# A change to a kernel

A Trainium2 kernel in Tile. Each change is traced through the code before it is run; then its result is given, and at the end why.

## The inputs

From the reference program:

~~~python
D_MODEL = 1024
BATCH = 1
SEQ = 2048
DEPTH = 1
HEAD_DIM = 64
NSA_HEADS = 8
NSA_KV_HEADS = 2
NSA_GROUP = NSA_HEADS // NSA_KV_HEADS
SWA_HEADS = 8
SWA_KV_HEADS = 2
SWA_GROUP = SWA_HEADS // SWA_KV_HEADS
NSA_WIDTH = NSA_HEADS * HEAD_DIM
SWA_WIDTH = SWA_HEADS * HEAD_DIM
NSA_KV_WIDTH = NSA_KV_HEADS * HEAD_DIM
SWA_KV_WIDTH = SWA_KV_HEADS * HEAD_DIM
CMP_LEN = 32
CMP_STRIDE = 16
CMP_HIDDEN = 256
SLC_LEN = 64
SLC_TOPK = 8
NSA_WINDOW = 256
SLC_QUERY_CHUNK = 64
SWA_WINDOW = 128
BAND_BLOCK = 128
N_GROUPS = 4
EXPERTS_PER_GROUP = 8
N_EXPERTS = N_GROUPS * EXPERTS_PER_GROUP
EXPERT_TOPK = 2
EXPERT_FF = 256
MOE_BLOCK = 128
IN_SIZES = (NSA_WIDTH, NSA_KV_WIDTH, NSA_KV_WIDTH, NSA_KV_WIDTH, NSA_KV_WIDTH, NSA_KV_WIDTH, NSA_KV_WIDTH,
            3 * NSA_HEADS, SWA_WIDTH, SWA_KV_WIDTH, SWA_KV_WIDTH, 2 * D_MODEL)
IN_WIDTH = sum(IN_SIZES)
RMS_EPS = 1e-6
NEG_INF = -1e30
FORCE_SCORE = 1e9
kernel_name = "hybrid_nsa_swa_sinks_hier_moe"
def setup_inputs(seed: int = 0) -> dict:
    key = jax.random.key(seed)
    ks = jax.random.split(key, 24)
    f32 = jnp.float32
    L = DEPTH
    d = HEAD_DIM
    def nrm(k, shape, scale):
        return jax.random.normal(k, shape, f32) * scale
    return {
        "x": nrm(ks[0], (BATCH, SEQ, D_MODEL), 1.0),
        "norm_mix_g": 1.0 + nrm(ks[1], (L, D_MODEL), 0.02),
        "w_in": nrm(ks[2], (L, D_MODEL, IN_WIDTH), D_MODEL ** -0.5),
        "cmp_pos_k": nrm(ks[3], (L, CMP_LEN, d), 0.1),
        "cmp_w1_k": nrm(ks[4], (L, CMP_LEN * d, CMP_HIDDEN), (CMP_LEN * d) ** -0.5),
        "cmp_w2_k": nrm(ks[5], (L, CMP_HIDDEN, d), CMP_HIDDEN ** -0.5),
        "cmp_pos_v": nrm(ks[6], (L, CMP_LEN, d), 0.1),
        "cmp_w1_v": nrm(ks[7], (L, CMP_LEN * d, CMP_HIDDEN), (CMP_LEN * d) ** -0.5),
        "cmp_w2_v": nrm(ks[8], (L, CMP_HIDDEN, d), CMP_HIDDEN ** -0.5),
        "sinks": nrm(ks[9], (L, SWA_HEADS), 0.5),
        "w_a": nrm(ks[10], (L, NSA_WIDTH, D_MODEL), NSA_WIDTH ** -0.5),
        "w_b": nrm(ks[11], (L, SWA_WIDTH, D_MODEL), SWA_WIDTH ** -0.5),
        "w_o": nrm(ks[12], (L, D_MODEL, D_MODEL), D_MODEL ** -0.5),
        "norm_ffn_g": 1.0 + nrm(ks[13], (L, D_MODEL), 0.02),
        "w_group": nrm(ks[14], (L, D_MODEL, N_GROUPS), D_MODEL ** -0.5),
        "b_group": nrm(ks[15], (L, N_GROUPS), 0.01),
        "w_expert": nrm(ks[16], (L, D_MODEL, N_EXPERTS), D_MODEL ** -0.5),
        "b_expert": nrm(ks[17], (L, N_EXPERTS), 0.01),
        "w_gate_e": nrm(ks[18], (L, N_EXPERTS, D_MODEL, EXPERT_FF), D_MODEL ** -0.5),
        "w_up_e": nrm(ks[19], (L, N_EXPERTS, D_MODEL, EXPERT_FF), D_MODEL ** -0.5),
        "w_down_e": nrm(ks[20], (L, N_EXPERTS, EXPERT_FF, D_MODEL), EXPERT_FF ** -0.5),
        "norm_final_g": 1.0 + nrm(ks[21], (D_MODEL,), 0.02),
    }
def setup_inputs(seed=0):
    import zlib
    import numpy as np
    out = dict(_drawn_inputs(seed))
    spreads = {}
    factors = {'norm_mix_g': 3.059,
     'cmp_pos_k': 6.895,
     'b_group': 64.0,
     'b_expert': 18.37,
     'norm_final_g': 7.54,
     'cmp_pos_v': 4.593,
     'sinks': 8.0,
     'norm_ffn_g': 4.681}
    for name, (base, spread) in spreads.items():
        noise = np.random.default_rng([zlib.crc32(name.encode()), seed]).standard_normal(out[name].shape)
        drawn = base * np.exp(spread * noise) if base else spread * noise
        out[name] = jnp.asarray(drawn.astype(out[name].dtype))
    for name, factor in factors.items():
        out[name] = (out[name] * factor).astype(out[name].dtype)
    return out
~~~

## The kernel

This version passes the check below. Parts that the changes do not touch are left out, as marked.

~~~python
from bisect import insort
from collections import deque
from contextlib import ExitStack
import heapq
import numpy as np
import concourse.bass as bass
import concourse.tile as tile
from concourse import mybir
from concourse.masks import make_identity
F32 = mybir.dt.float32
F32R = mybir.dt.float32r
BF = mybir.dt.bfloat16
# ... lines 13 to 19 left out
S = 2048
D = 1024
# ... lines 22 to 30 left out
    def op(self, eng, cost, *deps):
        s = max([self.t[eng], self.t["T"] if eng != "T" else 0.0] + [d + HOP for d in deps])
        self.t[eng] = s + cost
        return s + cost
    def dma(self, mb, n=1):
# ... lines 36 to 92 left out
    def give(self, t):
        self.f.append(t + HOP)
        if self.parent is not None:
            self.parent.give(t)
class Core:
    def __init__(self, tc, ctx):
        self.tc, self.nc, self.W = tc, tc.nc, Weave()
        nc = tc.nc
        self.V, self.A, self.G, self.T, self.dma = nc.vector, nc.scalar, nc.gpsimd, nc.tensor, nc.sync.dma_start
        self.cp = ctx.enter_context(tc.tile_pool(name="const", bufs=1))
        self.dp = ctx.enter_context(tc.tile_pool(name="dram", bufs=1, space=DRAM))
        self.ps = ctx.enter_context(tc.tile_pool(name="psum", bufs=8, space=PSUM))
        self.banks = Ring(8)
        self.ident = self.cp.tile([128, 128], F32, name="ident")
# ... lines 107 to 112 left out
        return self.ps.tile([128, 512], dt, name="bank")
    def pool(self, name, bufs=1, side=None):
# ... lines 115 to 117 left out
    def keep(self, name, bufs=1, side=None):
# ... lines 119 to 131 left out
        self.A.copy(out=hi, in_=src)
        self.V.tensor_tensor(out=lo, in0=src, in1=hi.bitcast(F32), op=ALU.subtract)
    def apart(self, hi, lo, src, t, n, done, pool_ok=False):
        W = self.W
        self.A.copy(out=hi, in_=src)
# ... lines 137 to 143 left out
    def mm3(self, out, wh, wl, xh, xl, first, last, **kw):
        mm = self.T.matmul
        mm(out, lhsT=wh, rhs=xh, start=first, stop=False, **kw)
        mm(out, lhsT=wh, rhs=xl, start=False, stop=False, **kw)
        mm(out, lhsT=wl, rhs=xh, start=False, stop=last, **kw)
    def rsqrt(self, r, v, pool, tag):
        V = self.V
# ... lines 151 to 159 left out
        V.tensor_scalar(k, v.bitcast(I32), 1, None, op0=ALU.logical_shift_right)
# ... lines 161 to 163 left out
        V.tensor_tensor(out=r, in0=r, in1=t, op=ALU.mult)
        square()
        V.tensor_scalar(u, t, 0.375, -1.25, op0=ALU.mult, op1=ALU.add)
        V.tensor_tensor(out=u, in0=u, in1=t, op=ALU.mult)
        V.scalar_tensor_tensor(out=r, in0=u, scalar=1.875, in1=r, op0=ALU.add, op1=ALU.mult)
# ... lines 169 to 188 left out
class Columns:
    def __init__(self, K, ctx, w_in):
        self.K, self.w_in = K, w_in
        tc = K.tc
        self.hp = ctx.enter_context(tc.tile_pool(name="fh", bufs=1, side="right"))
        self.wp = ctx.enter_context(tc.tile_pool(name="fw", bufs=2, side="right"))
        self.H, self.tok = {}, {}
        self.w, self.raws = {}, deque()
        self.rawR, self.wR = Ring(2), Ring(2)
    def tiles(self):
        return [[self.hp.tile([128, 4, 512], F32R, name=f"fh{w}{f}") for f in range(2)] for w in "hl"]
    def fetch(self, key, c0, pool=None):
        K, W = self.K, self.K.W
# ... lines 202 to 206 left out
        def done(t):
# ... lines 208 to 212 left out
        K, W = self.K, self.K.W
        W.spawn((0,), self.splitter(len(seq)))
        for key, c0 in seq:
# ... lines 216 to 221 left out
    def splitter(self, n):
        K = self.K
        for _ in range(n):
            yield lambda: max(self.raws[0][2], self.wR.ready()) if self.raws and self.wR.f else NEVER
            key, raw, t = self.raws.popleft()
            self.wR.take()
            wh, wl = [self.wp.tile([128, 8, 128], F32R, name=n) for n in ("fwh", "fwl")]
            def done(t, key=key, wh=wh, wl=wl):
# ... lines 230 to 232 left out
    def column(self, key, ch, ring, out, last=False, hook=None):
        K, W = self.K, self.K.W
# ... lines 235 to 254 left out
def projections(K, F, x, norm_g, w_v, consts, tables, done):
    nc, tc, W, sc, dma = K.nc, K.tc, K.W, K.sc, K.dma
    V, A, T = K.V, K.A, K.T
    hp, close_h = K.pool("hT")
# ... lines 259 to 265 left out
    gb = gp.tile([128, D], F32, name="gb")
# ... lines 267 to 272 left out
    def xpair(n):
# ... lines 274 to 277 left out
        def square(j):
# ... lines 279 to 282 left out
            if not left[0]:
                W.later(t, lambda: norm() if ch == 0 or whole(ch - 1) else waiting.append(norm))
        def norm():
# ... lines 286 to 289 left out
            for j in range(2):
                V.scalar_tensor_tensor(xt[:, j], xt[:, j], rs[:, j:j + 1], gb, op0=ALU.mult, op1=ALU.mult)
                ready[j] = W.op("V", 1.13)
        for j in range(2):
            dma(xt[:, j], x[n * 256 + j * 128:n * 256 + j * 128 + 128, :])
            W.later(W.dma(0.52), lambda j=j: square(j))
            if n + j == 0:
                dma(gb, spread_row(norm_g, D))
        for j in range(2):
            qs = slice(n % 2 * 256 + j * 128, n % 2 * 256 + j * 128 + 128)
            for f in range(2):
# ... lines 301 to 303 left out
                for k in range(4):
                    kk = f * 4 + k
                    T.transpose(ps[:, k, :], xt[:, j, kk * 128:(kk + 1) * 128], K.ident)
                def there(tt, f=f):
# ... lines 308 to 312 left out
                    if parts[ch, f] == 4:
                        F.tok[ch, f] = tt
# ... lines 315 to 326 left out
    def k_out(kd):
        def out(ch, ps, t):
            a = sp.tile([128, 512], F32R, name="sh")
            b = sp.tile([128, 512], F32R, name="sl")
            def put(t):
                psR.give(t)
                for gi in range(2):
                    for w, s in enumerate((b, a)):
# ... lines 335 to 338 left out
    def q_out(gg, h0):
        def out(ch, ps, t):
# ... lines 341 to 343 left out
            def second():
# ... lines 345 to 347 left out
                for j in range(2):
                    for w, s in enumerate((a, b)):
# ... lines 350 to 363 left out
    def keys():
        heads = [(sc["k"][0], 768), (sc["k"][1], 1024), (sc["k"][2], 1816)]
        for n, (kd, c0) in enumerate(heads):
# ... lines 367 to 370 left out
            F.fetch(("k", n), c0, wx if n == 2 else None)
        for ch in range(4):
            for n, (kd, c0) in enumerate(heads):
                yield from F.column(("k", n), ch, psR, k_out(kd))
# ... lines 375 to 380 left out
    vw = 408
    def values():
        wv, close_v = K.pool("w1v", bufs=1)
        vws = {}
        def load(c):
            raw = wv.tile([128, 2, vw], F32, name="vraw", bufs=2)
            wh = wv.tile([128, 2, vw], F32R, name=f"vwh{c}")
            wl = wv.tile([128, 2, vw], F32R, name=f"vwl{c}")
            dma(raw, w_v[c])
            def done(t):
# ... lines 391 to 394 left out
            W.later(t, lambda: K.apart(wh, wl, raw, t, 816, done))
# ... lines 396 to 399 left out
        gate = {}
        def gates(ch, t, vt, tv):
            yield lambda: max(tv + HOP, gate[ch][1].ready() if t == 0 else 0.0)
            if t == 0:
                gate[ch][1].take()
                gate[ch][0] = K.bank()
            pg = gate[ch][0]
            T.transpose(pg[0:24, t * 128:t * 128 + 128], vt[:, 256:280], K.ident)
            tt = W.op("T", 0.1)
            if t == 3:
                gs = sp.tile([24, 512], F32, name="sg")
                A.activation(gs, pg[0:24], AF.Sigmoid)
                gate[ch][1].give(W.op("A", 0.5, tt))
                dma(sc["gate"][:, ch * 512:(ch + 1) * 512], gs)
        for ch in range(4):
            gate[ch] = [None, tmR]
            for t in range(4):
                ts = slice(t * 128, t * 128 + 128)
                for k in range(8):
                    yield lambda: (max(F.tok.get((ch, k // 4), NEVER), vws[k // 2][2], 0.0 if k else psR.ready()) + HOP
# ... lines 420 to 424 left out
                    K.mm3(ps[:, :vw], F.H[ch][0][k // 4][:, k % 4, ts], F.H[ch][1][k // 4][:, k % 4, ts],
# ... lines 426 to 428 left out
                A.copy(out=vt[:, :vw], in_=ps[:, :vw])
# ... lines 430 to 437 left out
        for n, (key, c0) in enumerate(seq):
# ... lines 439 to 441 left out
            for ch in range(4):
                yield from F.column(key, ch, psR, out, last=ch == 3)
# ... lines 444 to 446 left out
        done()
    seq = [(("c", 0), 512), (("c", 1), 640)]
    outs = [c_out(sc["c"][0]), c_out(sc["c"][1])]
    for c in list(range(4, 8)) + list(range(4)):
        seq.append((("q", c), (0 if c < 4 else 1304) + (c % 4) * 128))
        outs.append(q_out(c // 2, (c % 2) * 2))
# ... lines 453 to 457 left out
def merge_gates(K, F, order, finished, attended):
    W, sc, dma = K.W, K.sc, K.dma
    ring = K.ring(2)
    stores = []
    def run():
        for i, ch in enumerate(order):
            fresh = [[None] * 2 for _ in range(2)]
            def hook(k, t):
                if k % 4 == 3 and i < 3:
                    f, nc = k // 4, order[i + 1]
                    for w in range(2):
                        fresh[w][f] = F.hp.tile([128, 4, 512], F32R, name=f"fh{'hl'[w]}{f}")
# ... lines 470 to 472 left out
                    F.tok[nc, f] = t
            def out(ch, ps, t):
                def put(c=c):
# ... lines 476 to 481 left out
                    stores.append(t)
                    finished(ch, t)
                W.later(max([t] + stores[-3:-2]), put)
            for c in range(16):
                if i == 3 and c == 16 - KEPT and not attended():
                    yield lambda: 0.0 if attended() else NEVER
                yield from F.column(("m", i, c), ch, ring, out, last=True, hook=hook if c == 15 else None)
    W.spawn((9,), run())
def scratch(dp):
# ... lines 491 to 495 left out
    sc["gate"] = dp.tile([24, S], F32, name="gate")
# ... lines 497 to 501 left out
    sc["x2"] = dp.tile([S, D], F32, name="x2")
    sc["h2"] = dp.tile([S, D], F32, name="h2")
    sc["list"] = [dp.tile([NE * CAP, 2], F32, name=f"list{a}") for a in range(4)]
    return sc
NEG = -1e30
# ... lines 507 to 513 stand in the diff
    v = np.float32(v)
    m, e = np.frexp(np.float64(v))
    hi = np.float32(np.ldexp(np.round(m * 4096) / 4096, e))
    return float(hi), float(np.float32(v - hi))
def slopes():
    s = (2.0 ** (-8.0 * np.arange(1, 17) / 16)).astype(np.float32)
    return s[:8], s[8:]
def compress(K, pos, w1, w2, kc, vc, ring, done):
    nc, tc, W, sc = K.nc, K.tc, K.W, K.sc
    with ExitStack() as ctx:
        wp = ctx.enter_context(tc.tile_pool(name="cw", bufs=1))
        xp = ctx.enter_context(tc.tile_pool(name="cx", bufs=1))
        bp = ctx.enter_context(tc.tile_pool(name="cb", bufs=2))
        for kv in range(2):
# ... lines 528 to 534 left out
            def chunk(c):
                raw = wp.tile([128, 256], F32, name="craw", bufs=2)
                wh = wp.tile([128, 256], F32R, name="cwh", bufs=3)
                wl = wp.tile([128, 256], F32R, name="cwl", bufs=3)
# ... lines 539 to 546 left out
            w2t = wp.tile([128, 2, 128], F32, name="cw2")
            for b in range(2):
                nc.sync.dma_start(w2t[:, :, b * 64:b * 64 + 64], w2[kv].rearrange("(f p) d -> p f d", p=128))
            pt = wp.tile([128, 16], F32, name="cpos")
# ... lines 551 to 574 left out
            for r in range(16):
# ... lines 576 to 580 left out
                for f in range(2):
                    fs = slice(f * 128, f * 128 + 128)
                    K.mm3(ph[:, f], wh[:, fs], wl[:, fs], xh, xl, r == 0 and f == 0, r == 15 and f == 1,
                          skip_group_check=True)
# ... lines 585 to 594 left out
            if kv == 0:
# ... lines 596 to 599 left out
                for gi in range(2):
                    kb, ka = kc[gi]
                    nc.scalar.copy(out=kb[0:64, :], in_=ps[0:64, gi, :])
                    nc.scalar.copy(out=ka[64:128, :], in_=ps[64:128, gi, :])
                    nc.vector.tensor_tensor(out=ka[0:64, :], in0=ps[0:64, gi, :], in1=kb[0:64, :].bitcast(F32),
# ... lines 605 to 616 left out
        done(t)
def attention_consts(K, cp, sinks):
    nc, tc, dp, dma = K.nc, K.tc, K.dp, K.dma
    V, G = K.V, K.G
    s_swa, s_nsa = slopes()
    io = dict(allow_small_or_imprecise_dtypes=True)
    KC = [(cp.tile([97, 128], F32R, name=f"kcb{gi}"), cp.tile([128, 128], F32R, name=f"kca{gi}"))
# ... lines 624 to 630 left out
    with tc.tile_pool(name="ini", bufs=1) as ip:
        for o in range(0, S, 1024):
            oneh = ip.tile([32, 1024], F32, name="big")
            G.memset(oneh, 1.0)
            G.affine_select(out=oneh, in_=oneh, pattern=[[1, 1024]], compare_op=ALU.is_ge, fill=0.0, base=o,
                            channel_multiplier=-64)
            G.affine_select(out=oneh, in_=oneh, pattern=[[-1, 1024]], compare_op=ALU.is_ge, fill=0.0, base=63 - o,
                            channel_multiplier=64)
            dma(d_one[0, 0:NB, o:o + 1024], oneh[0:NB, :])
        pos = ip.tile([16, 128], F32, name="pos")
        G.iota(pos, pattern=[[1, 128]], base=0, channel_multiplier=128, **io)
# ... lines 642 to 645 left out
        G.iota(par[:, 0, :], pattern=[[1, 256]], base=0, channel_multiplier=0, **io)
        G.iota(par[:, 1, 0:128], pattern=[[1, 128]], base=128, channel_multiplier=0, **io)
        G.iota(par[:, 1, 128:256], pattern=[[1, 128]], base=0, channel_multiplier=0, **io)
# ... lines 649 to 659 left out
        G.iota(crow, pattern=[[16, 128]], base=31, channel_multiplier=0, **io)
        for w, ss in enumerate((s_nsa, s_swa)):
            for gi in range(2):
                sl = ip.tile([1, 2, 4, 128], F32, name="big")
                for h in range(4):
                    for j, v in enumerate(f32r_parts(ss[gi * 4 + h])):
# ... lines 666 to 670 left out
        G.iota(qr, pattern=[[1, 128]], base=128, channel_multiplier=0, **io)
# ... lines 672 to 680 left out
        for gi in range(2):
            kb = KC[gi][0].bitcast(F32)
            V.memset(kb[64:97, :], 0.0)
            for j in range(2):
                dma(kb[64 + NB + j:65 + NB + j, :], crow)
            dma(kb[96:97, :], ones_r[0:1, :])
    def tri(t, cond, base, cm, step):
        G.affine_select(out=t, in_=t, pattern=[[step, 128]], compare_op=cond, fill=NEG, base=base,
                        channel_multiplier=cm)
    mc = cp.tile([128, 512], F32, name="mc")
    mw = cp.tile([128, 384], F32, name="mw")
    mb = cp.tile([128, 256], F32, name="mb")
    mb0 = cp.tile([128, 256], F32, name="mb0")
    for t, n in ((mc, 512), (mw, 384), (mb, 256), (mb0, 256)):
        G.memset(t, 0.0)
        tri(t[:, n - 128:], ALU.is_ge, 0, 1, -1)
    tri(mw[:, 0:128], ALU.is_ge, -1, -1, 1)
    tri(mb[:, 0:128], ALU.is_ge, 0, -1, 1)
    tri(mb0[:, 0:128], ALU.is_ge, -127, 0, 1)
    mm = cp.tile([128, 256], F32, name="mm")
# ... lines 701 to 718 stand in the diff
    G.memset(ov, 1.0)
    o32 = ov[:, 0:32]
    for cmp, pat, base, cm, fill in ((ALU.is_ge, -4, 0, 1, 0.0), (ALU.is_ge, 4, 2, -1, 0.0),
                                     (ALU.not_equal, -4, -3, 1, 0.5), (ALU.not_equal, -4, 1, 1, 0.5)):
        G.affine_select(out=o32, in_=o32, pattern=[[pat, 32]], compare_op=cmp, fill=fill, base=base,
                        channel_multiplier=cm)
    sb = cp.tile([128, 16, 32], F32, name="sb")
    G.memset(sb, 0.0)
    for hf in range(2):
        t = sb[hf * 64:hf * 64 + 64]
        for cmp, base, fill in ((ALU.is_ge, hf, NEG), (ALU.not_equal, hf, 1e9), (ALU.not_equal, hf - 1, 1e9)):
            G.affine_select(out=t, in_=t, pattern=[[2, 16], [-1, 32]], compare_op=cmp, fill=fill, base=base,
                            channel_multiplier=0)
    G.memset(sb[:, :, 0:1], 1e9)
# ... lines 733 to 740 stand in the diff
    ctx = ExitStack()
    kp = ctx.enter_context(tc.tile_pool(name="kp", bufs=1))
    qp = ctx.enter_context(tc.tile_pool(name="aq", bufs=3))
    pp = ctx.enter_context(tc.tile_pool(name="ap", bufs=NP))
    wp = ctx.enter_context(tc.tile_pool(name="aw", bufs=3))
# ... lines 746 to 754 stand in the diff
    def keys_a(job, b):
        kb = kp.tile([97, S], F32R, name=f"kb{1 - b}", padded_shape=[97, 2193])
        ka = kp.tile([128, S], F32R, name=f"ka{1 - b}", padded_shape=[128, 2193])
        f, a, kd = kb.bitcast(F32), ka.bitcast(F32), sc["k"][b][jobs[job][1]]
        ts = []
        for c0, c1 in ((0, 512), (512, S)):
            s = slice(c0, c1)
# ... lines 762 to 764 left out
            ts.append(W.dma(1.0e-3 * (c1 - c0), 3) + 5.0)
        ops[job, b] = kb, ka, ts
    def vals_a(job):
        gi = jobs[job][1]
        vs = []
        for b in range(2):
            v = kp.tile([128, 16, 64], F32, name=f"v{2 * (job - 2) + b}", padded_shape=[128, 17, 64])
            dma(v, sc["v"][b][:, :, gi * 64:gi * 64 + 64].rearrange("t p c -> p t c"))
            vs.append(v)
        W.dma(1.0)
        vals[job] = vs
    def open_a():
        npool.append(ctx.enter_context(tc.tile_pool(name="anp", bufs=1)))
# ... lines 778 to 784 left out
    def keys_b(job):
        gi = jobs[job][1]
        kb = kp.tile([97, 17, 129], F32R, name=f"kb{job}", padded_shape=[97, 17, 129])
        ka = kp.tile([128, 17, 129], F32R, name=f"ka{job}", padded_shape=[128, 17, 129])
        v = kp.tile([128, 16, 64], F32, name=f"v{2 * job}", padded_shape=[128, 17, 64])
        vp = kp.tile([128, 17, 64], F32, name=f"v{2 * job + 1}", padded_shape=[128, 17, 64])
        f, a, kd = kb.bitcast(F32), ka.bitcast(F32), sc["k"][2][gi]
# ... lines 792 to 798 left out
        for j in range(2):
            ps = d_pos[1 + j:2 + j].rearrange("r (t k) -> r t k", k=128)
            dma(f[64 + 2 * j:66 + 2 * j, 1:, 0:128], ps.to_broadcast([2, 16, 128]))
        with nc.allow_non_contiguous_dma(reason="one column per key tile"):
            dma(f[68:70, :, 128:129], d_ones[:, 0:17, None].to_broadcast([2, 17, 1]))
        dma(f[96:97].rearrange("r t k -> r (t k)"), d_ones[:, 0:2193])
        dma(v, sc["v"][2][:, :, gi * 64:gi * 64 + 64].rearrange("t p c -> p t c"))
        G.memset(vp, 0.0)
        W.op("G", 3.5)
        for p0, p1 in ((0, 112), (112, 127)):
            dma(vp[p0:p1, 1:, :], sc["v"][2][:, p0 + 1:p1 + 1, gi * 64:gi * 64 + 64].rearrange("t p c -> p t c"))
        ops[job] = kb.rearrange("r t k -> r (t k)"), ka.rearrange("r t k -> r (t k)"), v, vp, W.dma(2.7, 12) + 3.0
    def query_b(job, p):
        if job == 0:
            Qb.append(qp.tile([97, 4, 128], F32R, name=f"qb{p}", bufs=1))
# ... lines 814 to 819 left out
    sR, pmR, uR, pR = K.ring(2), K.ring(2), K.ring(2), Ring(NP)
# ... lines 821 to 823 left out
    def at(*key):
        return lambda: st.get(key, NEVER)
    def maxpass(q1, kb, lo, n, mask, rows, tok):
        nch = (n + 511) // 512
        mx = sm.tile([128, 4, 4], F32, name="mx")
        for c in range(nch):
            for h in range(4):
                yield lambda: max(tok + HOP, pmR.ready())
# ... lines 832 to 835 left out
                T.matmul(ps[:, :w], lhsT=q1[0:rows, h, :], rhs=kb[0:rows, a:a + w], start=True, stop=True)
# ... lines 837 to 839 left out
                else:
                    junk = sm.tile([128, 512], BF, name="junk", bufs=1)
                    V.tensor_tensor_reduce(out=junk[:, :w], in0=ps[:, :w], in1=mask[:, mask.shape[1] - w:],
# ... lines 843 to 846 left out
        yield from negmax(q1, mx, nch, t)
    def negmax(q1, mx, nch, tok, clip=False):
# ... lines 849 to 851 left out
        elif nch == 1:
# ... lines 853 to 855 left out
        tok = W.op("V", 0.6, tok)
        yield lambda: max(tok + HOP, pmR.ready())
        pmR.take()
        t = K.bank()[0:66]
        for h in range(4):
            T.matmul(t[:, h * 128:h * 128 + 128], lhsT=nm[:, h:h + 1].to_broadcast([128, 66]), rhs=identr, start=True,
                     stop=True, skip_group_check=True)
# ... lines 863 to 881 stand in the diff
            T.matmul(u[hp * 64:hp * 64 + 64, 0], lhsT=v, rhs=p[:, 2 * hp:2 * hp + 2, :], start=first, stop=last,
                     skip_group_check=True)
        return W.op("T", 0.43)
    def add(out, a, b, *deps):
        tv = max([W.t["V"]] + list(deps)) + 0.9
        tg = max([W.t["G"]] + list(deps)) + 1.33
        e, n, c = (G, "G", 1.33) if tg < tv + 1.2 else (V, "V", 0.9)
        e.tensor_tensor(out=out, in0=a, in1=b, op=ALU.add)
        return W.op(n, c, *deps)
# ... lines 891 to 900 stand in the diff
            if guard:
                V.tensor_scalar(r, z, 1e-30, None, op0=ALU.max)
                V.reciprocal(r, r)
            else:
                V.reciprocal(r, z)
            t = W.op("V", 1.75, t)
            def gated():
                G.tensor_tensor(out=r, in0=r, in1=gate, op=ALU.mult)
                W.later(W.op("G", 0.85), times)
            def times():
                o = wp.tile([128, 2, 128], F32, name="o", bufs=5)
                V.tensor_tensor(out=o, in0=u[:, 0], in1=r, op=ALU.mult)
                t = W.op("V", 0.5)
                uR.give(t)
                W.later(t, lambda: done(o))
            if gate is not None:
                W.later(t, gated)
            else:
                times()
        ends.append((zt, emit))
    def q_load(gg, i, q1s):
        q2 = qp.tile([128, 4, 128], F32R, name="q2")
# ... lines 923 to 925 left out
        dma(q2.bitcast(F32).rearrange("p h q -> p (h q)"), src.rearrange("w d h q -> (w d) (h q)"))
        W.dma(0.26 + 0.13 * len(q1s), 1 + len(q1s))
        return q2
    def o_store(b, i, gi, o):
        dma(sc["o"][b][i // 4][gi][:, :, (i % 4) * 128:(i % 4) * 128 + 128], o)
        t = W.dma(0.13)
        st["stored"] = st.get("stored", 0) + 1
        if st["stored"] == 64:
# ... lines 934 to 958 stand in the diff
        if e["o"] is None:
            e["o"] = o
        else:
            G.tensor_tensor(out=e["o"], in0=e["o"], in1=o, op=ALU.add)
            W.op("G", 0.85)
        e["n"] += 1
        if e["n"] == 3:
            o_store(0, i, jobs[job][1], e["o"])
            del d[job, i]
    queue = deque()
    def weigh():
        for n, (job, i) in enumerate(seq):
            names = "q" if jobs[job][0] == "swa" else "wq"
            bs = branches(job, i)
            for name in names:
                key = (job, i, name)
# ... lines 975 to 983 stand in the diff
            if i == 15 and job < 3:
                keys_a((2, 2, 3)[job], (1, 0, 0)[job])
            if (job, i) == (0, 3):
                keys_b(1)
            if (job, i) == (1, 16 - DEPTH):
# ... lines 989 to 992 left out
    def weighted(item):
        unit, (p, tp), v, j, n = item
        if j == 0:
            uR.take()
            unit["u"] = flat(K.bank(), 2, 2, 128)
# ... lines 998 to 1017 stand in the diff
            vals_a(job + 2)
        summed[0] += 1
    left = [32, 32] + [sum(min(3, i + 1) + i + 2 for i in range(16))] * 2
    def values():
        total, units = sum(left), 32 + 3 * 32
        ended = 0
        while summed[0] < total or ended < units:
            def when():
                ts = [e[0] for e in ends]
                banks = len(uR.f)
                for unit, (p, tp), v, j, n in queue:
                    if j == 0:
# ... lines 1030 to 1032 left out
                        tp = max(tp, uR.ready())
                    ts.append(tp)
# ... lines 1035 to 1045 left out
            while True:
# ... lines 1047 to 1050 left out
                elif queue and queue[0][1][1] + HOP <= now + 0.1 and (queue[0][3] or uR.ready() <= now + 0.1):
                    weighted(queue.popleft())
# ... lines 1053 to 1058 left out
        job, i = seq[n]
# ... lines 1060 to 1069 left out
    def single(job, gi, i):
        q1 = Qb[i % 4]
        d[job, i] = dict(q1=q1, q2=q_load(2 + gi, i, [q1]))
        if job not in ops:
            yield lambda: 0.0 if job in ops else NEVER
        yield from maxpass(q1, ops[job][0], i * 129 + 1, 256, mb if i else mb0, 70, max(W.t["D"] + 5.0, ops[job][4]))
        st[job, i, "q"] = W.last
    def compressed(job, gi, i, p):
        q1, qw = Qa[0][p], Qa[1][p]
        q2 = q_load(gi, i, [q1, qw])
        gb = npool[0].tile([128, 2, 3, 128], F32, name="gb", bufs=4)
        for hp in range(2):
            r = (4 * gi + 2 * hp) * 3
            dma(gb[hp * 64:hp * 64 + 64].rearrange("p a b q -> p (a b) q"),
                sc["gate"][None, r:r + 6, i * 128:i * 128 + 128].to_broadcast([64, 6, 128]))
        d[job, i] = dict(q1=q1, q2=q2, qw=qw, gb=gb, o=None, n=0)
        tq = W.dma(0.39, 2) + 3.0
        st["load", job, i] = tq
        kb, ka = KC[gi]
# ... lines 1089 to 1091 left out
        ps = flat(K.bank(), 4, 128)
        for h in range(4):
            T.matmul(ps[:, h, :], lhsT=q1[0:96, h, :], rhs=kb[0:96, :], start=True, stop=True)
        t = W.op("T", 0.45)
        junk = sm.tile([128, 512], BF, name="junk", bufs=1)
        for h in range(4):
            V.tensor_tensor_reduce(out=junk[:, 0:128], in0=ps[:, h, :], in1=mm[:, 128 - 8 * i:256 - 8 * i],
                                   scale=1.0, scalar=-3e38, op0=ALU.add, op1=ALU.max, accum_out=mx[:, h, 0:1])
        t = W.op("V", 1.6, t)
# ... lines 1101 to 1107 stand in the diff
            pmR.take()
            im = flat(K.bank(), 4, 33)
            for h in range(4):
                T.matmul(im[:, h, :], lhsT=p[:, h, :], rhs=ov, start=True, stop=True)
            t = W.op("T", 0.9)
# ... lines 1113 to 1115 left out
            V.tensor_tensor(out=wi, in0=im[:, :, 0:32], in1=rz[:, :, None].to_broadcast([128, 4, 32]),
# ... lines 1117 to 1121 left out
            V.tensor_tensor(out=sco, in0=sco, in1=sb[:, i, :], op=ALU.add)
            t8 = sm.tile([128, 8], F32, name="t8")
            V.max(out=t8, in_=sco)
            so = sm.tile([128, 32], F32, name="so", bufs=2)
            V.match_replace(out=so, in_to_replace=t8, in_values=sco, imm_value=2e30)
# ... lines 1127 to 1133 stand in the diff
            pmR.take()
            t = K.bank(F32R)[0:32, 0:128]
            T.transpose(t, bi, identr)
            A.copy(out=q1[64:64 + NB], in_=t.bitcast(F32)[0:NB, None, :].to_broadcast([NB, 4, 128]))
            t = W.op("A", 0.65, W.op("T", 0.16))
            pmR.give(t)
        else:
            t = tn
# ... lines 1142 to 1144 left out
    def selected(job, i):
        key = "cmp", job, i
        yield lambda: max(st.get(key, NEVER), operand(job, 0, i))
        yield from maxpass(d[job, i]["q1"], ops[job, 0][0], 0, 128 * i + 128, mc, 96, max(st[key], operand(job, 0, i)))
        st[job, i, "q"] = W.last
    def window(job, i):
        lo = 128 * max(0, i - 2)
        key = "load", job, i
        yield lambda: max(st.get(key, NEVER), operand(job, 1, i))
        yield from maxpass(d[job, i]["qw"], ops[job, 1][0], lo, 128 * i + 128 - lo, mw, 96,
                           max(st[key], operand(job, 1, i)))
# ... lines 1156 to 1159 left out
    def packed():
        yield at(0, 2, "q")
        yield from compress(K, *cmp_in, KC, VC, K.ring(1), lambda t: st.__setitem__("comp", t))
    for n, th in enumerate((weigh(), values(), packed())):
# ... lines 1164 to 1167 left out
def route_setup(K):
    nc, tc, cp, sc = K.nc, K.tc, K.cp, K.sc
    V, G = nc.vector, nc.gpsimd
    io = dict(allow_small_or_imprecise_dtypes=True)
    rt = {}
    i32 = rt["i32"] = cp.tile([128, NE], F32, name="i32")
    G.iota(i32, pattern=[[1, NE]], base=0, channel_multiplier=0, **io)
    ebase = rt["ebase"] = cp.tile([128, NE], F32, name="ebase")
    G.iota(ebase, pattern=[[CAP, NE]], base=0, channel_multiplier=0, **io)
    tri = rt["tri"] = cp.tile([128, 128], BF, name="trib")
    V.memset(tri, 1.0)
    G.affine_select(out=tri, in_=tri, pattern=[[1, 128]], compare_op=ALU.is_gt, fill=0.0, base=0,
                    channel_multiplier=-1)
    one = rt["one"] = cp.tile([128, 128], BF, name="oneb")
# ... lines 1182 to 1185 left out
    G.iota(iw[:, :, :, 0], pattern=[[128, 16], [0, 2]], base=-S, channel_multiplier=1, **io)
    with tc.tile_pool(name="pad", bufs=1) as pp:
# ... lines 1188 to 1194 left out
def merge(K, x, w_a, w_b, w_o, norm_g, w_r, b_r, rt, order, gates, closing, moe):
    nc, tc, W, sc, dma = K.nc, K.tc, K.W, K.sc, K.dma
    V, A, G, T = K.V, K.A, K.G, K.T
# ... lines 1198 to 1200 left out
    wp, close_w = K.pool("wab")
# ... lines 1202 to 1205 left out
    K.rawR = rawR
    def raw_load(src, parts, hi, lo, done):
# ... lines 1208 to 1211 left out
        def end(t):
            rawR.give(t)
            done(t)
        t = W.dma(0.52)
        W.later(t, lambda: K.apart(hi, lo, raw if parts is None else raw.rearrange("p (k n) -> p k n", k=parts), t, 1024,
                                   end, pool_ok=True))
    def weights():
        for b, (n, w) in enumerate((("a", w_a), ("b", w_b))):
            wv = w.rearrange("(g p l d) n -> g l p d n", g=2, p=2, l=2)
            for k in range(4):
                if not rawR.f:
                    yield lambda: 0.0 if rawR.f else NEVER
                hi, lo = [wp.tile([128, D], F32R, name=f"w{n}{k}{h}") for h in "hl"]
                raw_load(lambda raw: [(raw[hp * 64:hp * 64 + 64, :], wv[k // 2, k % 2, hp]) for hp in range(2)], None,
                         hi, lo, lambda t, b=b, k=k, hi=hi, lo=lo: Wab.__setitem__((b, k), (hi, lo, t)))
    def mixers():
        for i, (ch, h) in enumerate(halves):
# ... lines 1229 to 1241 left out
    def sigmoids():
        for i, (ch, h) in enumerate(halves):
            for q in range(4):
# ... lines 1245 to 1250 left out
                def act(sg=sg):
# ... lines 1252 to 1254 left out
                    sgs.append((sg, t))
                W.later(W.dma(0.52), act)
    def mix():
        for i, (ch, h) in enumerate(halves):
            for m in range(8):
                ms = slice(m * 128, m * 128 + 128)
                for b in range(2):
                    for k in range(4):
# ... lines 1263 to 1267 left out
                        K.mm3(y[:, b], Wab[b, k][0][:, ms], Wab[b, k][1][:, ms], O[i, b][0][:, k], O[i, b][1][:, k],
                              k == 0, k == 3, skip_group_check=True)
                        t = W.op("T", 0.33)
                W.spawn((0, i, m), gate(i, ch, h, m, y, t))
# ... lines 1272 to 1274 left out
    st = dict(gate=0, placed=0, routed=0)
    cur = {}
    def gate(i, ch, h, m, y, t):
        yield lambda: (sgs[0][1] + HOP if st["gate"] == i * 8 + m and sgs and (m % 2 or outR.f) else NEVER)
        st["gate"] += 1
# ... lines 1280 to 1287 left out
        V.tensor_tensor(out=sg[:, :, j], in0=y, in1=sg[:, :, j], op=ALU.mult)
        t = W.op("V", 0.6, t)
        yR.give(t)
        def add():
            G.tensor_tensor(out=out[:, j], in0=sg[:, 0, j], in1=sg[:, 1, j], op=ALU.add)
            t = W.op("G", 0.65)
            if j:
                sgR.give(t)
                dma(sc["mix"][ch][:, m - 1:m + 1, h * 256:h * 256 + 256], out)
                t = W.dma(0.26)
                outR.give(t)
                mixed[i, m // 4] = t
                if m % 4 == 1:
                    del mixed[i, m // 4]
                if i == len(halves) - 1 and m == 7:
                    second()
# ... lines 1304 to 1326 left out
    def second():
# ... lines 1328 to 1330 left out
        hp, close_hp = K.pool("hh3", bufs=1)
        cp, close_c = K.pool("c3")
        tp, close_t = K.pool("t3", bufs=3)
        gb = cp.tile([128, D], F32, name="gb3")
        dma(gb, spread_row(norm_g, D))
# ... lines 1336 to 1346 left out
        hT, parts, scale, scaled = {}, {}, {}, {}
# ... lines 1348 to 1469 left out
    W, sc = K.W, K.sc
    V, A, G, T = K.V, K.A, K.G, K.T
# ... lines 1472 to 1483 left out
    V.tensor_tensor(out=other, in0=rt["i32"][:, None, 0:4].to_broadcast([128, N, 4]),
                    in1=gk[:, :, 0:1].to_broadcast([128, N, 4]), op=ALU.not_equal)
    ml = tl("ml", 4, 8)
    V.scalar_tensor_tensor(out=ml, in0=other[:, :, :, None].to_broadcast([128, N, 4, 8]), scalar=-3e38,
                           in1=lg[:, :, 8:40].rearrange("p t (g j) -> p t g j", g=4), op0=ALU.mult, op1=ALU.add)
# ... lines 1489 to 1492 left out
        V.tensor_tensor(out=e, in0=rt["i32"][:, None, :].to_broadcast([128, N, NE]),
                        in1=ek[:, :, k:k + 1].to_broadcast([128, N, NE]), op=ALU.is_equal)
        E.append(e)
    ob = tl("ob", NE, dt=BF)
    V.tensor_tensor(out=ob, in0=E[0], in1=E[1], op=ALU.add)
    t = W.op("V", 2.3)
    e4, d = tl("e4", 4), tl("d12")
    V.tensor_tensor(out=e4, in0=lg[:, :, 0:4], in1=gm[:, :, 0:1].to_broadcast([128, N, 4]), op=ALU.subtract)
    V.tensor_tensor(out=d, in0=em[:, :, 1], in1=em[:, :, 0], op=ALU.subtract)
# ... lines 1502 to 1521 left out
    V.tensor_reduce(out=pg, in_=e4, axis=AX.X, op=ALU.add)
    V.scalar_tensor_tensor(out=pg, in0=d, scalar=1.0, in1=pg, op0=ALU.add, op1=ALU.mult)
    V.reciprocal(iw[:, :, 0, 1], pg)
    V.tensor_tensor(out=iw[:, :, 1, 1], in0=iw[:, :, 0, 1], in1=d, op=ALU.mult)
    tw = W.op("V", 0.7, ta)
    pos = tl("pos", NE)
    V.tensor_tensor(out=pos, in0=pw[:, 0:N], in1=run[:, None, :].to_broadcast([128, N, NE]), op=ALU.add)
# ... lines 1529 to 1534 left out
    V.tensor_copy(out=si, in_=sl)
    t = W.op("V", 1.1, t)
    V.tensor_tensor(out=run, in0=pw[:, N], in1=run, op=ALU.add)
# ... lines 1538 to 1555 left out
def moe_setup(K):
    cp, V, G = K.cp, K.V, K.G
# ... lines 1558 to 1564 left out
    G.affine_select(out=own, in_=own, pattern=[[-2, NE]], compare_op=ALU.is_ge, fill=0.0, base=0, channel_multiplier=1)
    G.affine_select(out=own, in_=own, pattern=[[2, NE]], compare_op=ALU.is_ge, fill=0.0, base=1, channel_multiplier=-1)
    lt = tl("lt", NE)
    G.memset(lt, 1.0)
    G.affine_select(out=lt, in_=lt, pattern=[[-2, NE]], compare_op=ALU.is_ge, fill=0.0, base=-2, channel_multiplier=1)
    v = tl("v", NE)
    G.iota(v, pattern=[[-2, NE]], base=0, channel_multiplier=1, **io)
    V.tensor_tensor(out=v, in0=v, in1=own, op=ALU.mult)
    par = tl("par", 1)
    V.tensor_reduce(out=par, in_=v, axis=AX.X, op=ALU.add)
    first = tl("first", 1)
    V.tensor_scalar(first, par, -1.0, 1.0, op0=ALU.mult, op1=ALU.add)
    r32 = tl("r32", NE)
    G.iota(r32, pattern=[[1, NE]], base=0, channel_multiplier=0, **io)
    ev = tl("ev", NE)
    V.tensor_tensor(out=ev, in0=r32, in1=own, op=ALU.mult)
    e = tl("e", 1)
    V.tensor_reduce(out=e, in_=ev, axis=AX.X, op=ALU.add)
    own0 = tl("own0", NE)
    V.tensor_scalar(own0, own, first, None, op0=ALU.mult)
# ... lines 1585 to 1594 left out
    V.tensor_scalar(bl, bl, par, None, op0=ALU.is_equal)
    return ms
class Moe:
    def __init__(self, K, rt, ms, order, wgu, wd, final_g, out):
        self.K, self.rt, self.ms, self.w, self.final_g, self.out = K, rt, ms, (wgu, wd), final_g, out
        self.tiles = [ch * 4 + t for ch in order for t in range(4)]
# ... lines 1601 to 1607 left out
        K = self.K
# ... lines 1609 to 1616 left out
        K = self.K
# ... lines 1618 to 1620 left out
    def freed(self):
        K = self.K
        self.mark = len(K.kept)
        self.cp = K.keep("mc")
        self.gb = self.cp.tile([128, D], F32, name="gbf")
# ... lines 1626 to 1637 left out
        K, W, used = self.K, self.K.W, self.used
# ... lines 1639 to 1657 left out
    def chunk(self, n, c, raw, t):
        K = self.K
        hi, lo = self.chunk_tiles(n, c)
        def done(t):
# ... lines 1662 to 1666 left out
        self.K.V.tensor_scalar(k, src, float(S), None, op0=ALU.add)
        return k
    def gather(self, tk, top=S):
        K = self.K
        xg = self.xg.tile([128, D], F32, name="xg")
        K.G.indirect_dma_start(out=xg, out_offset=None, in_=K.sc["h2"][0:top],
                               in_offset=bass.IndirectOffsetOnAxis(ap=tk, axis=0), bounds_check=top - 1,
                               oob_is_err=False)
        return xg
    def scatter(self, y, tk, top=S):
        K = self.K
        K.G.indirect_dma_start(out=K.sc["x2"][0:top], out_offset=bass.IndirectOffsetOnAxis(ap=tk, axis=0), in_=y,
                               in_offset=None, bounds_check=top - 1, oob_is_err=False, compute_op=ALU.add)
# ... lines 1680 to 1687 left out
        W = self.K.W
# ... lines 1689 to 1691 left out
    def first_lists(self):
        K, W = self.K, self.K.W
        tp = W.t["G"] + 2.0
# ... lines 1695 to 1710 left out
        K.V.tensor_copy(out=w, in_=lp[:, 1])
# ... lines 1712 to 1717 left out
    def lists(self):
        K, W, rt, ms = self.K, self.K.W, self.rt, self.ms
        sc, dma, V, T, cp = K.sc, K.dma, K.V, K.T, self.cp
        tmR, thR = self.tmR, self.thR
        tp = W.t["G"] + 2.0
# ... lines 1723 to 1880 left out
    def rest(self):
# ... lines 1882 to 1924 left out
        tn = cp.tile([1, 1], I32, name="tn")
# ... lines 1926 to 1975 left out
        for t in range(16):
            xs.append(xp.tile([128, D], F32, name="xf"))
# ... lines 1978 to 1993 left out
def block_kernel(tc, x, norm_mix_g, w_cols, w_vals, cmp_pos_k, cmp_w1_k, cmp_w2_k, cmp_pos_v, cmp_w1_v, cmp_w2_v, sinks,
                 w_a, w_b, w_o, norm_ffn_g, w_group, b_group, w_expert, b_expert, w_gu_e, w_down_e, norm_final_g,
                 out):
    with ExitStack() as ctx:
# ... lines 1998 to 2001 left out
        with tc.manual_schedule(engines=COMPUTE):
            right = ExitStack()
            F = Columns(K, right, w_cols)
            C = {}
            cs = ExitStack()
# ... lines 2007 to 2041 left out
def kernel(**inputs):
# ... lines 2043 to 2049 left out
    for name in _INS:
        a = np.ascontiguousarray(inputs[name])
        arrays[f"in_{name}_dram"] = a
        args.append(nc.dram_tensor(f"in_{name}_dram", a.shape, mybir.dt.from_np(a.dtype), kind="ExternalInput").ap())
    args.append(nc.dram_tensor("out_0_dram", (1, S, D), F32, kind="ExternalOutput").ap())
# ... lines 2055 to 2058 left out
~~~

## The check

Each version is built for the chip and then run in the instruction-level simulator with its race detector on. The run must end, and the outputs must be finite and agree with the reference within bounds. A version can fail by a data race, a semaphore race, a deadlock, NaN or inf, wrong values, a read of memory that it has not written, or a refusal by the build. The simulator fills memory that was never written with NaN and refuses most reads of bytes that still belong to an earlier tile. Tile gives a tile its slot at its first write; tiles of one tag take their slots in the order in which the code first writes them, while other ready work may be reordered; a deadlock over slots is found when the kernel is built.

## Change 1, to the kernel above

~~~diff
--- before.py
+++ after.py
@@ -507,7 +507,7 @@
 NB = 30
 DEPTH = 3
 KEPT = 4
-NP = 8
+NP = 10
 BATCH = 4
 AGE = 4.0
 def f32r_parts(v):
@@ -701,18 +701,6 @@
     G.memset(mm, 0.0)
     G.affine_select(out=mm, in_=mm, pattern=[[-16, 256]], compare_op=ALU.is_ge, fill=NEG,
                     base=-31 + 16 * 128, channel_multiplier=1)
-    md, mt, mp, mp0 = [cp.tile([128, 128], BF, name=f"m{n}") for n in range(4)]
-    mk = cp.tile([128, 16, 128], BF, name="mk")
-    for t in (md, mt, mp, mp0, mk):
-        G.memset(t, 0.0)
-    tri(md, ALU.is_ge, 0, -1, 1)
-    tri(mt, ALU.is_ge, -1, 1, -1)
-    tri(mp, ALU.is_ge, 0, 1, -1)
-    tri(mp0, ALU.is_ge, -127, 1, 0)
-    G.affine_select(out=mk, in_=mk, pattern=[[128, 16], [1, 128]], compare_op=ALU.is_ge, fill=NEG, base=-31,
-                    channel_multiplier=-16)
-    identb = cp.tile([128, 128], BF, name="identb")
-    V.tensor_copy(identb, K.ident)
     identr = cp.tile([128, 128], F32R, name="identr")
     V.tensor_copy(identr, K.ident)
     ov = cp.tile([128, 33], F32, name="ov")
@@ -733,8 +721,7 @@
     ones = cp.tile([128, 64], F32, name="ones")
     V.memset(ones, 1.0)
     return dict(KC=KC, VC=VC, one=d_one, pos=d_pos, ones_d=d_ones, slope=d_slope, sink=d_sink, mc=mc, mw=mw, mb=mb,
-                mb0=mb0, mm=mm, md=md, mt=mt, mp=mp, mp0=mp0, mk=mk, identb=identb, identr=identr, ov=ov, sb=sb,
-                ones=ones)
+                mb0=mb0, mm=mm, identr=identr, ov=ov, sb=sb, ones=ones)
 def attention(K, cmp_in, C, finished):
     nc, tc, W, sc, dma = K.nc, K.tc, K.W, K.sc, K.dma
     V, A, G, T = K.V, K.A, K.G, K.T
@@ -746,9 +733,9 @@
     sm = ctx.enter_context(tc.tile_pool(name="asm", bufs=4))
     KC, VC, d_one, d_pos, d_ones, d_slope, d_sink = [C[k] for k in
                                                      ("KC", "VC", "one", "pos", "ones_d", "slope", "sink")]
-    mc, mw, mb, mb0, mm, md, mt, mp, mp0, mk = [C[k] for k in ("mc", "mw", "mb", "mb0", "mm", "md", "mt", "mp",
-                                                               "mp0", "mk")]
-    identb, identr, ov, sb, ones = [C[k] for k in ("identb", "identr", "ov", "sb", "ones")]
+    mc, mw, mb, mb0, mm, identr, ov, sb, ones = [C[k] for k in ("mc", "mw", "mb", "mb0", "mm", "identr", "ov", "sb",
+                                                                "ones")]
+    md, mt, mp, mp0 = (0, -1, 1), (-1, 1, -1), (0, 1, -1), (-127, 1, 0)
     jobs = [("swa", 0), ("swa", 1), ("nsa", 0), ("nsa", 1)]
     seq = [(job, i) for job in range(4) for i in range(16)]
     ops, vals, Qb, Qa, npool = {}, {}, [], [], []
@@ -863,19 +850,22 @@
         A.copy(out=q1[96:97].rearrange("p h q -> p (h q)"), in_=t[0:1])
         W.last = W.op("A", 0.65, W.op("T", 0.27))
         pmR.give(W.last)
-    def unit(q1, q2, kb, ka, masks, tok):
+    def unit(q1, q2, kb, ka, mask, tok):
         yield lambda: max(tok() + HOP, sR.ready(), pR.ready())
         sR.take()
         pR.take()
         ps = flat(K.bank(), 4, 128)
         T.matmul(ps, lhsT=kb, rhs=q1, start=True, stop=False)
-        for m in masks:
-            T.matmul(ps, lhsT=identb, rhs=m[:, None, :].to_broadcast([128, 4, 128]), start=False, stop=False)
         T.matmul(ps, lhsT=ka, rhs=q2, start=False, stop=True)
         p = pp.tile([128, 4, 128], F32, name="p")
         A.activation(p, ps, AF.Exp)
-        t = W.op("A", 0.65, W.op("T", 0.462 + 0.231 * len(masks)))
+        t = W.op("A", 0.65, W.op("T", 0.462))
         sR.give(t)
+        if mask is not None:
+            base, a, b = mask
+            G.affine_select(out=p, in_=p, pattern=[[0, 4], [b, 128]], compare_op=ALU.is_ge, fill=0.0, base=base,
+                            channel_multiplier=a)
+            t = W.op("G", 0.75, t)
         W.last = p, t
     def pv(u, v, p, first, last):
         for hp in range(2):
@@ -891,10 +881,11 @@
     def scaled(u, zs, zt, done, gate=None, guard=False, held=None):
         def emit():
             z = u[:, 1]
-            for hp in range(2):
-                T.matmul(z[hp * 64:hp * 64 + 64], lhsT=ones, rhs=zs[:, 2 * hp:2 * hp + 2, :], start=True,
-                         stop=True, skip_group_check=True)
-            t = W.op("T", 0.43)
+            for n, part in enumerate(zs):
+                for hp in range(2):
+                    T.matmul(z[hp * 64:hp * 64 + 64], lhsT=ones, rhs=part[:, 2 * hp:2 * hp + 2, :], start=n == 0,
+                             stop=n == len(zs) - 1, skip_group_check=True)
+            t = W.op("T", 0.43 * len(zs))
             if held is not None:
                 pR.give(t)
             r = wp.tile([128, 2, 128], F32, name="rz", bufs=2)
@@ -934,25 +925,25 @@
             ctx.close()
             finished(t)
     d = {}
-    def tile(kb, ka, v, t, masks):
+    def tile(kb, ka, v, t, mask):
         s = slice(t * 128, t * 128 + 128)
-        return kb[:, s], ka[:, s], v[:, t, :], masks
+        return kb[:, s], ka[:, s], v[:, t, :], mask
     def branches(job, i):
         kind, gi = jobs[job]
         e = d[job, i]
         if kind == "swa":
             kb, ka, v, vp, _ = ops[job]
             c0, c1 = slice(i * 129 + 1, i * 129 + 129), slice(i * 129 + 129, i * 129 + 257)
-            yield ("q", e["q1"], e["q2"], [(kb[:, c0], ka[:, c0], vp[:, i, :], [mp if i else mp0]),
-                                           (kb[:, c1], ka[:, c1], v[:, i, :], [md])], None,
+            yield ("q", e["q1"], e["q2"], [(kb[:, c0], ka[:, c0], vp[:, i, :], mp if i else mp0),
+                                           (kb[:, c1], ka[:, c1], v[:, i, :], md)], None,
                    lambda o: o_store(1, i, gi, o))
             return
         (kbw, kaw, _), (vs, vw) = ops[job, 1], vals[job]
-        yield ("w", e["qw"], e["q2"], [tile(kbw, kaw, vw, t, [md] if t == i else [mt] if t == i - 2 else [])
+        yield ("w", e["qw"], e["q2"], [tile(kbw, kaw, vw, t, md if t == i else mt if t == i - 2 else None)
                                        for t in range(max(0, i - 2), i + 1)], e["gb"][:, :, 2, :],
                lambda o: gather(job, i, o))
         kbs, kas, _ = ops[job, 0]
-        yield ("q", e["q1"], e["q2"], [tile(kbs, kas, vs, t, [md] if t == i else []) for t in range(i + 1)],
+        yield ("q", e["q1"], e["q2"], [tile(kbs, kas, vs, t, md if t == i else None) for t in range(i + 1)],
                e["gb"][:, :, 1, :], lambda o: gather(job, i, o))
     def gather(job, i, o):
         e = d[job, i]
@@ -975,9 +966,9 @@
                 if key not in st:
                     yield lambda: NEVER if key not in st else st[key] + HOP
                 _, q1, q2, tiles, gate, done = next(bs)
-                u = dict(job=job, gate=gate, done=done, guard=False)
-                for j, (kb, ka, v, masks) in enumerate(tiles):
-                    yield from unit(q1, q2, kb, ka, masks, at(*key))
+                u = dict(job=job, gate=gate, done=done, guard=False, chains=2 if (job, i, name) == (3, 15, "q") else 1)
+                for j, (kb, ka, v, mask) in enumerate(tiles):
+                    yield from unit(q1, q2, kb, ka, mask, at(*key))
                     queue.append((u, W.last, v, j, len(tiles)))
                 if (job, i, name) == (2, 15, "w"):
                     keys_a(3, 1)
@@ -998,20 +989,23 @@
         u = unit["u"]
         t = pv(u, v, p, j == 0, j == n - 1)
         if n == 1:
-            scaled(u, p, tp, unit["done"], gate=unit["gate"], guard=unit["guard"], held=p)
-        elif j == 0:
-            unit["first"] = p, t, tp, t
+            scaled(u, [p], tp, unit["done"], gate=unit["gate"], guard=unit["guard"], held=p)
         else:
-            if j == 1:
-                p0, t0, tp0, tv0 = unit["first"]
-                unit["zs"] = wp.tile([128, 4, 128], F32, name="zs", bufs=2)
-                unit["zt"] = add(unit["zs"], p0, p, tp0, tp)
-                pR.give(max(unit["zt"], tv0))
+            c = j % unit["chains"]
+            if j == c:
+                unit["first", c] = p, t, tp, t
             else:
-                unit["zt"] = add(unit["zs"], unit["zs"], p, unit["zt"], tp)
-            pR.give(max(unit["zt"], t))
+                if j < 2 * unit["chains"]:
+                    p0, t0, tp0, tv0 = unit["first", c]
+                    unit["zs", c] = wp.tile([128, 4, 128], F32, name="zs", bufs=2)
+                    unit["zt", c] = add(unit["zs", c], p0, p, tp0, tp)
+                    pR.give(max(unit["zt", c], tv0))
+                else:
+                    unit["zt", c] = add(unit["zs", c], unit["zs", c], p, unit["zt", c], tp)
+                pR.give(max(unit["zt", c], t))
             if j == n - 1:
-                scaled(u, unit["zs"], unit["zt"], unit["done"], gate=unit["gate"])
+                cs = range(unit["chains"])
+                scaled(u, [unit["zs", c] for c in cs], max(unit["zt", c] for c in cs), unit["done"], gate=unit["gate"])
         job = unit["job"]
         left[job] -= 1
         if left[job] == 0 and job < 2:
@@ -1101,7 +1095,7 @@
         pmR.give(t)
         yield from negmax(q1, mx, 1, t, clip=True)
         tn = W.last
-        yield from unit(q1, q2, kb, ka, [mk[:, i, :]], lambda: tn)
+        yield from unit(q1, q2, kb, ka, (128 * i - 31, -16, 1), lambda: tn)
         p, tp = W.last
         if i >= 4:
             yield lambda: max(tp + HOP, pmR.ready())
@@ -1127,7 +1121,7 @@
             bi = sm.tile([128, 32], F32R, name="bi", bufs=2)
             V.tensor_scalar(bi, so, 1e30, NEG, op0=ALU.is_lt, op1=ALU.mult)
             tb = W.op("V", 3.0, t)
-        queue.append((dict(job=job, gate=gb[:, :, 0, :], done=lambda o: gather(job, i, o), guard=i == 0),
+        queue.append((dict(job=job, gate=gb[:, :, 0, :], done=lambda o: gather(job, i, o), guard=i == 0, chains=1),
                       (p, tp), VC[:, gi, :], 0, 1))
         if i >= 4:
             yield lambda: max(tb + HOP, pmR.ready())
~~~

### Trace

1. The diff, hunk by hunk.
- `NP = 8` to `10`: tag `p` in pool `ap` and `Ring(NP)`.
- Constants: the BF tiles `md, mt, mp, mp0, mk, identb` go. The `C` dict and its unpacking shrink to match. Four names become tuples `(base, a, b)`.
- `unit`: the mask matmuls into the score bank go. A GpSimd `affine_select` on `p` follows the Exp.
- `scaled`: `zs` becomes a list, and the z matmuls accumulate over its parts.
- `tile`, `branches`: one mask or `None`.
- `weigh`: `chains` is 2 only for `(3, 15, "q")`.
- `weighted`: per-chain `first`, `zs`, `zt`.
- `compressed`: mask `(128 * i - 31, -16, 1)`, and `chains=1` in its queue entry.

2. Space. Per partition, `p` grows by 2 x 2048 = 4096 bytes. Removed are `mk` 16*128*2 = 4096, four masks of 256, and `identb` 256, so 5376 bytes. Growth is negative in total, though the pools differ. No printed line makes this a refusal.

3. Do the tuples select the same elements? Old `tri(md, ALU.is_ge, 0, -1, 1)` has base 0, channel multiplier -1, step 1, which keeps q - k >= 0. The new call has `channel_multiplier=a` = -1 and `[b, 128]` with b = 1, so it is the same. `mt` keeps -1 + k - q >= 0, `mp` keeps k - q >= 0, and `mp0` keeps k >= 127; all are unchanged. Old `mk` at slice i is 128i - 31 - 16k + q, as is the new triple. The `[0, 4]` step repeats over heads, as `to_broadcast([128, 4, 128])` did. Selection is exact.

4. Operands. `p` is F32 in SBUF from pool `ap`, so GpSimd may touch it; no PSUM operand is given to it. The in-place select reads what `A.activation(p, ps, AF.Exp)` wrote, and Tile orders ACT to Pool and Pool to PE. The score group is now start on `kb`, stop on `ka`, in one bank, and it is well formed.

5. Two-part z sums. With parts n = 0, 1 and hp = 0, 1, the order is part 0 start for partitions 0-63, part 0 start for 64-127, then part 1 without start for both. Does a start clear the other half's bits? The Trainium skill's PSUM page gives the zero region as bank x written quadrants, and the halves are different quadrants. `u[:, 0]` in the same bank has finished accumulating, and only bits are cleared, not data. Part 1 therefore adds as intended. With one part this equals the old code.

6. Chains by hand, n = 16, chains = 2. j = 0 gives c = 0, stored. j = 1 gives c = 1, stored. j = 2 is below 4, so `zs,0` = p0 + p2, and p0 and p2 are given back. j = 3 does `zs,1` = p1 + p3. j = 4 adds to chain 0, and j = 15 adds to chain 1. Every p enters once and every ring token returns once: 2 stored, then 2 + 2 given, then 12. With chains = 1, j = 0 is stored, j = 1 satisfies `j < 2`, and later j accumulate, as before. For n = 1, `[p]` with `held=p` returns the token in `emit`. The keys `"first", c` are written before they are read.

7. Slots of `zs`, `bufs=2`. The last unit needs both. Its first sum is written at j = 2 and its second at j = 3. The second is safe if the z matmuls of `(3, 15, "w")`, if those are the other occupant, have been emitted earlier. They sit in `ends` with time `zt`, and `values` chooses between ends and queue in lines that are left out. Modelled time favours it: the add costs 0.9 on VectorE or 1.33 on GpSimd, while three pv steps cost 1.29 plus Exp waits. A deadlock here is possible but not shown.

8. Slots of `p`. Chain 1 keeps p1 until j = 3 while p0 and p2 are released. The old code also released out of order through `held`. At most two are retained among 10, so `weigh` cannot be starved by them.

9. What does Exp see now? Before, -1e30 was added in PSUM before Exp, so a masked element gave 0. Now Exp runs on the raw score minus a row maximum. That maximum still comes from `maxpass` with `mb` or `mb0`, which exclude masked keys. A future key may therefore exceed the maximum; by how much?

10. The key operand carries positions (`d_pos` rows) and the query side carries slopes from `f32r_parts(ss[...])`. `slopes()` returns `s[:8], s[8:]` as `s_swa, s_nsa`, so the steepest swa slope is 2^-0.5 = 0.7071. The bias is positive in key position. In the diagonal tile with q = 0 and k = 127, the bias above the query's own key is 127 * 0.7071 = 89.8. The fp32 exponential overflows above about 88.7.

11. The content term. `norm_mix_g` is scaled by 3.059, so q and k have elements of about 3 and q.k/8 has a spread of about 9.4. The row maximum for the steep head lies about 10 above zero. Element (q = 0, k = 127) needs a content score of about +9 to overflow, roughly one chance in six. Elements (q = 0, k = 126), (q = 1, k = 127) and their neighbours add more trials, over 16 query tiles. Some element of `p` becomes +inf with near certainty, on job 0 already.

12. The compressed branch has the same exposure. `crow` reaches 31 + 16*127 = 2063, and the steepest nsa slope is 2^-4.5 = 0.0442, so a late compressed key at i = 0 is about 89 above an early query, plus its content score. `clip=True` makes the negated maximum 1e29 in the rows with no kept key (i = 0, q < 31), and the ones row 96 of `kb` adds it to every key's score, so without the -1e30 added before Exp those rows overflow whatever the position lead.

13. Does the inf reach an output? `affine_select` with `fill=0.0` replaces exactly those elements, since they lie in the masked region. The pv matmuls and sums follow the select, so the final numbers should be right. Kept elements are at most about 1. The fault is thus an inf produced by ACT and read by the select on Pool. Whether the check rejects such an intermediate is not settled by a printed line; the Trainium skill does not say.

14. Fully masked compressed rows (i = 0, q < 31): p is all zero, z = 0, `guard` makes it 1e-30, and the product is 0. After the select this is unchanged.

15. Weighing. Selection, accumulation, names and tokens close. The `zs` slots in the last unit are a small open risk. The certain change in behaviour is Exp on unmasked future scores, which overflows in the first sliding-window tiles. If intermediates are held to finiteness, it is met in the simulator, provided the build finds no deadlock over the `zs` slots. If only outputs are judged, the version should pass, with the select's `fill=0.0` as the closing line. The forecast leans to an inf on the way.

Verdict before the run: it produces NaN or inf (chance of passing: 45 in 100).

### Result

The version produced NaN or inf.

~~~text
NonfiniteError: dt.float32@bank_3423_set:[[512, 128], [1, 512]]_acted has 24 nonfinite elements, 0.03662109375%
~~~

## Trying a fix

Steps 9 to 12 found it: the 24 nonfinite elements in bank_3423 are results of `A.activation(p, ps, AF.Exp)`, 24 of 128 x 512 (0.0366%). A repair must bound masked scores before Exp; a VectorE minimum does so without restoring the mask matmuls.

~~~diff
--- before.py
+++ after.py
@@ -859,8 +859,15 @@
         T.matmul(ps, lhsT=ka, rhs=q2, start=False, stop=True)
         p = pp.tile([128, 4, 128], F32, name="p")
-        A.activation(p, ps, AF.Exp)
-        t = W.op("A", 0.65, W.op("T", 0.462))
-        sR.give(t)
-        if mask is not None:
+        t = W.op("T", 0.462)
+        if mask is None:
+            A.activation(p, ps, AF.Exp)
+            t = W.op("A", 0.65, t)
+            sR.give(t)
+        else:
+            V.tensor_scalar(p, ps, 60.0, None, op0=ALU.min)
+            t = W.op("V", 0.7, t)
+            sR.give(t)
+            A.activation(p, p, AF.Exp)
+            t = W.op("A", 0.65, t)
             base, a, b = mask
             G.affine_select(out=p, in_=p, pattern=[[0, 4], [b, 128]], compare_op=ALU.is_ge, fill=0.0, base=base,
~~~

Every masked tile, compressed ones included, now gives Exp at most 60, so about 1.1e26, finite, and the select still writes 0 there. Kept scores lie near or below 0, so the minimum leaves them alone. No tile is added. The extra VectorE instruction shifts the modelled times and therefore the emission order; the two `zs` slots in the last unit are the main remaining risk, beside an unseen later fault. Chance of passing: 80 in 100.

The patched version passed the check.

The run confirms that no nonfinite value, race or slot deadlock remains under this check; it was not run on a chip. The patch cures the overflow and keeps masking on Pool. It gives up the direct path: masked tiles take a VectorE pass before Exp. The bound also covers tiles whose position lead is small, at most 127 * 0.0442 = 5.6 on the nsa diagonal. "Kept scores lie near or below 0" rests partly on left-out lines of `negmax`.

## Why change 1 failed

The rule is the check's, "NaN or inf", applied here to an ACT result rather than to an output. Before the change, the -1e30 added in PSUM reached masked scores ahead of Exp, so they gave 0. By the code, `fill=0.0` replaces these elements before any sum, so no inf should reach an output, and the patch changes only values that the select discards, as long as kept scores stay below 60. The failing version was not run on a chip either. The message does not say which branch raised it.

The trace in hindsight. The forecast was right, and steps 9 to 12 decided it.

Step 13, "is not settled by a printed line", was fair: the check names "NaN or inf" as a failure but asks only that the outputs be finite. Step 15 carries the same doubt in "If intermediates are held to finiteness"; the result settles it.

Step 11's content spread and row maximum rest on left-out scaling and a guess. Its "on job 0 already" and step 15's "in the first sliding-window tiles" are not shown by the message.

Step 7's `zs` slot doubt rested on left-out lines. The failing version got past the build into the simulator, and the patched version passed with the two chains and `bufs=2` unchanged, so no slot deadlock was found in either.

To carry over. When a mask moves from before Exp to after it, compute the largest masked score minus the maximum taken over kept keys, position bias included, for each branch, and compare it with about 88.7, because this check rejects an inf that a later select would discard.
